# A change to a kernel

A Trainium2 kernel in Tile. Each change is traced through the code before it is run; then its result is given, and at the end why.

## The inputs

From the reference program:

~~~python
D_MODEL = 1024
BATCH = 1
SEQ = 256
DEPTH = 2
EPS = 1e-6
MLA_HEADS = 8
MLA_Q_LORA = 256
MLA_KV_LORA = 128
MLA_NOPE = 128
MLA_ROPE = 64
MLA_V = 128
MLA_QK = MLA_NOPE + MLA_ROPE
MLA_IN = MLA_Q_LORA + MLA_KV_LORA + MLA_ROPE
ROPE_THETA = 10000.0
Q_BLOCK = 128
MLSTM_HEADS = 8
MLSTM_V = D_MODEL // MLSTM_HEADS
MLSTM_QK = MLSTM_V // 2
MLSTM_QK_TOT = MLSTM_HEADS * MLSTM_QK
MLSTM_V_TOT = MLSTM_HEADS * MLSTM_V
MLSTM_IN = 2 * MLSTM_QK_TOT + MLSTM_V_TOT + D_MODEL + 2 * MLSTM_HEADS
MLSTM_CHUNK = 64
CONV_W = 4
GATE_CAP = 15.0
D_FF = 7 * D_MODEL // 2
N_EXPERTS = 8
TOP_K = 2
N_EVEN = (DEPTH + 1) // 2
N_ODD = DEPTH // 2
kernel_name = 'hybrid_mla_mlstm_moe_trunk'
~~~

The reference program's inputs, by name, type and shape:

~~~text
x: float32 [1, 256, 1024]
positions: int32 [1, 256]
norm_mix: float32 [2, 1024]
norm_ffn: float32 [2, 1024]
final_norm: float32 [1024]
mla_w_in: float32 [1, 1024, 448]
mla_q_norm: float32 [1, 256]
mla_w_qb: float32 [1, 256, 1536]
mla_kv_norm: float32 [1, 128]
mla_w_kvb: float32 [1, 128, 2048]
mla_w_out: float32 [1, 1024, 1024]
mlstm_w_in: float32 [1, 1024, 3088]
mlstm_conv_w: float32 [1, 4, 1024]
mlstm_conv_b: float32 [1, 1024]
mlstm_gate_b: float32 [1, 16]
mlstm_head_norm: float32 [1, 1024]
mlstm_w_out: float32 [1, 1024, 1024]
ffn_w_gate: float32 [1, 1024, 3584]
ffn_w_up: float32 [1, 1024, 3584]
ffn_w_down: float32 [1, 3584, 1024]
moe_router: float32 [1, 1024, 8]
moe_w_gate: float32 [1, 8, 1024, 3584]
moe_w_up: float32 [1, 8, 1024, 3584]
moe_w_down: float32 [1, 8, 3584, 1024]
~~~

## The kernel

This version passes the check below. Parts that the changes do not touch are left out, as marked.

~~~python
from contextlib import ExitStack
from functools import partial
import numpy as np
import concourse.bass as bass
import concourse.tile as tile
from concourse import mybir
from concourse.masks import make_identity
from concourse._compat import with_exitstack
F32 = mybir.dt.float32
F32R = mybir.dt.float32r
BF16 = mybir.dt.bfloat16
I32 = mybir.dt.int32
AF = mybir.ActivationFunctionType
OP = mybir.AluOpType
AX = mybir.AxisListType
P = 128
S = 256
NT = S // P
D = 1024
KB = D // P
EPS = 1e-6
HEADS = 8
Q_LORA, KV_LORA, NOPE, ROPE, VD = 256, 128, 128, 64, 128
QK = NOPE + ROPE
MLA_IN = Q_LORA + KV_LORA + ROPE
DFF = 3584
NCH = DFF // 512
NE = 8
MASKED = -1e30
SHIFT = 1000.0
TWO_PI = 6.283185307179586
NB_RAW = 9
NB_HI = 4
NB_LO = 4
AHEAD = 3
WARM1 = 0
PER = 1
POOL = 0
WARM2 = 2
FIRST = 2
SECOND = 3
T_LAG = 2
START0 = 5
START1 = 1
START2 = 6
START3 = 2
START4 = 4
EARLY = (4, 0, 0), (4, 0, 1), (0, 0, 0), (0, 0, 1)
def _parts_of_two_pi():
    parts, rest = [], TWO_PI
    for bits in (8, 8, 8):
        m, e = np.frexp(rest)
        piece = float(np.ldexp(np.floor(m * 2**bits), e - bits))
        parts.append(piece)
        rest -= piece
    parts.append(float(np.float32(rest)))
    return parts
@with_exitstack
def trunk(ctx: ExitStack, tc: tile.TileContext, out, rope_inv, x, positions, norm_mix, norm_ffn,
# ... lines 60 to 63 left out
    one = ctx.enter_context(tc.tile_pool(name="one", bufs=1))
    weights = ctx.enter_context(tc.tile_pool(name="weights", bufs=1))
    big = ctx.enter_context(tc.tile_pool(name="big", bufs=1))
    work = ctx.enter_context(tc.tile_pool(name="work", bufs=2))
    psum = ctx.enter_context(tc.tile_pool(name="psum", bufs=1, space=bass.MemoryType.PSUM))
    count = [0]
    def uniq(name):
        count[0] += 1
        return f"{name}_{count[0]}"
    def const(shape, dtype, name):
        return one.tile(shape, dtype, name=name, tag=name)
    def bigt(shape, dtype, name):
        return big.tile(shape, dtype, name=uniq(name), tag="big", bufs=6)
    SHARED = {"lat": "hid", "qr": "act", "rope_u": "ye_hi", "rope_v": "ye_lo", "pr": "act", "pT": "hid",
              "conv": "hid", "qks": "act", "y": "hid",
              "pack0": "hT_hi", "pack1": "hT_lo", "pack2": "ye_hi", "pos_i": "oh", "pos_f": "oh", "ang": "ohT", "turns": "ohT",
              "rows": "hT_hi", "rb": "oh", "g_rows": "oh", "nM": "ye_hi", "gr": "ohT", "Mr": "ohT"}
    def tmp(shape, dtype, name):
        tag = SHARED.get(name, name)
        return work.tile(shape, dtype, name=uniq(name), tag=tag, bufs={"act": 3, "junk": 1}.get(tag, 2))
    def ps(tag, shape, dtype=F32):
        return psum.tile(shape, dtype, name=uniq("ps_" + tag), tag=tag, bufs=4)
    def load(src, shape, key=None):
        if key in early:
            return early.pop(key)
        n = int(np.prod(shape[1:]))
        t = weights.tile([P, 2048], F32, name=uniq("raw"), tag="raw", bufs=NB_RAW)
        v = t[:, :n]
        if len(shape) == 3:
            v = v.rearrange("p (k c) -> p k c", k=shape[1])
        nc.sync.dma_start(v, src)
        return v
    early = {}
    held = []
    chores = []
    def load_early(src, key):
        early[key] = bigt([P] + list(src.shape[1:]), F32, "early")
        nc.gpsimd.dma_start(early[key], src)
    class Stream:
        def __init__(self):
            self.items, self.ready, self.later, self.at = [], [], [], 0
        def piece(self, src, shape, use, after=None, key=None):
            raw = []
            def get(j):
                if not raw:
                    raw.append(load(src, shape, key))
                v = raw[0]
                return split(v[:, 2 * j:2 * j + 2] if shape[1] == 4 else v[:, j])
            self.items.append((lambda: get(0), lambda w: use(0, w), None))
            self.items.append((lambda: get(1), lambda w: use(1, w), after))
        def fill(self, upto):
            while len(self.ready) < upto and self.at + len(self.ready) < len(self.items):
                self.ready.append(self.items[self.at + len(self.ready)][0]())
        def soon(self, n, f):
            self.later.append([n, f])
# ... lines 119 to 131 left out
    def split(v, sub=nc.vector):
        shape = list(v.shape)
        n = int(np.prod(shape[1:]))
        hi = weights.tile([P, 1024], F32R, name=uniq("whi"), tag="whi", bufs=NB_HI)[:, :n]
        lo = weights.tile([P, 1024], F32R, name=uniq("wlo"), tag="wlo", bufs=NB_LO)[:, :n]
        if len(shape) == 3:
            hi = hi.rearrange("p (k c) -> p k c", k=shape[1])
            lo = lo.rearrange("p (k c) -> p k c", k=shape[1])
        for _ in range(PER):
            if chores:
                chores.pop(0)()
        with ExitStack() as order:
            if held:
                for ins in held.pop(0):
                    order.enter_context(tc.issue_after(ins))
            nc.scalar.copy(hi, v)
            if sub:
                sub.tensor_sub(lo, v, hi.bitcast(F32))
        return hi, lo
    def mm3(o, l, r, start, stop):
        nc.tensor.matmul(o, l[0], r[0], start=start, stop=False)
        nc.tensor.matmul(o, l[0], r[1], start=False, stop=False)
        nc.tensor.matmul(o, l[1], r[0], start=False, stop=stop)
    def cols(w):
        return w.rearrange("(k p) c -> p k c", p=P)
    ident = const([P, P], F32, "ident")
    make_identity(nc, ident)
    xs = const([P, NT, D], F32, "xs")
# ... lines 160 to 162 left out
    PACKS = [("pack0", [(norm_mix[0:1].rearrange("l (b p) -> (l b) p", p=P), 8)]),
# ... lines 164 to 169 left out
    NCOL = 83
    COL_MIX0, COL_Q, COL_KV, COL_FFN, COL_MIX1, COL_CW, COL_CB, COL_HN = 0, 8, 10, 11, 27, 35, 67, 75
    packs = []
    def load_pack(i, queue):
        name, parts = PACKS[i]
        n = sum(rows for _, rows in parts)
        pack = tmp([n, P], F32, name)
        at_row = 0
        for src, rows in parts:
            queue.dma_start(pack[at_row:at_row + rows], src)
            at_row += rows
        packs.append((pack, n))
    load_pack(0, nc.scalar)
    pos_i = tmp([NT, P], I32, "pos_i")
    nc.gpsimd.dma_start(pos_i, positions.rearrange("o (b p) -> (o b) p", p=P))
    inv = const([P, ROPE // 2], F32, "inv")
    nc.scalar.dma_start(inv, rope_inv.to_broadcast([P, ROPE // 2]))
    raw_in = [load(cols(mla_w_in[0])[:, 4 * i:4 * i + 4], [P, 4, MLA_IN]) for i in range(2)]
    load_pack(1, nc.sync)
    raw_qb = [load(cols(mla_w_qb[0])[:, k], [P, HEADS * QK]) for k in range(2)]
    raw_kvb = load(mla_w_kvb[0], [P, HEADS * (NOPE + VD)])
    load_pack(2, nc.sync)
    gate_b = const([P, 2 * HEADS], F32, "gate_b")
    nc.gpsimd.dma_start(gate_b, mlstm_gate_b.to_broadcast([P, 2 * HEADS]))
    raw_g = const([P, KB, 2 * HEADS], F32, "raw_g")
    nc.sync.dma_start(raw_g, cols(mlstm_w_in[0])[:, :, 3072:3088])
    filler = const([P, 512], BF16, "filler")
    nc.vector.memset(filler, 1.0)
    def keep_warm(n):
        p = ps("b", [P, 512])
        for _ in range(n):
            nc.tensor.matmul(p, filler[:, :P], filler, start=True, stop=True)
    keep_warm(START0)
    identb = const([P, P], BF16, "identb")
    nc.gpsimd.tensor_copy(identb, ident)
    maskq = const([P, 3, P], BF16, "maskq")
    masks = const([P, 3, P], BF16, "masks")
    for m, sign in ((maskq, 1), (masks, -1)):
        nc.gpsimd.memset(m, 0.0)
        for b in (0, 2):
            nc.gpsimd.affine_select(out=m[:, b], in_=m[:, b], compare_op=OP.is_ge, fill=MASKED, base=0,
                                    pattern=[[-sign, P]], channel_multiplier=sign)
    upto = const([P, P], F32, "upto")
    nc.gpsimd.memset(upto, 1.0)
    nc.gpsimd.affine_select(out=upto, in_=upto, compare_op=OP.is_ge, fill=0.0, base=0,
                            pattern=[[1, P]], channel_multiplier=-1)
    ones = const([P, P], F32, "ones")
    nc.gpsimd.memset(ones, 1.0)
    beforeb = const([P, P], BF16, "beforeb")
    nc.gpsimd.memset(beforeb, 1.0)
    nc.gpsimd.affine_select(out=beforeb, in_=beforeb, compare_op=OP.is_gt, fill=0.0, base=0,
                            pattern=[[1, P]], channel_multiplier=-1)
    onesb = const([P, P], BF16, "onesb")
    nc.gpsimd.memset(onesb, 1.0)
    slots = const([P, S], F32, "slots")
    nc.gpsimd.iota(slots, pattern=[[1, S]], base=-int(SHIFT), channel_multiplier=0,
                   allow_small_or_imprecise_dtypes=True)
    earlier = const([P, NE, NE], F32, "earlier")
    nc.gpsimd.memset(earlier, 1.0)
    nc.gpsimd.affine_select(out=earlier, in_=earlier, compare_op=OP.is_gt, fill=0.0, base=0,
                            pattern=[[1, NE], [-1, NE]], channel_multiplier=0)
    R = 32 + HEADS
    gg = const([P, NT, R], F32, "gg")
# ... lines 233 to 238 left out
    def to_columns(i, c0):
        pack, n = packs[i]
        p = ps("b", [P, n])
        nc.tensor.transpose(p, pack, ident[:n, :n])
        nc.vector.tensor_copy(col[:, c0:c0 + n], p)
    def gain(i):
        return col[:, i:i + 1]
# ... lines 246 to 269 left out
    def rsqrt(ssq, scales, name):
        y, steps = rsqrt_steps(ssq, scales, name)
        for step in steps:
            step()
        return y
    def square_sum(src, acc):
        junk = tmp([P, 1024], BF16, "junk")[:, :int(np.prod(src.shape[1:]))]
        nc.scalar.activation(junk, src, AF.Square, accum_out=acc)
    class Turned:
        def __init__(self, gain0):
            self.gain0, self.p = gain0, {}
        def turn(self, b, h):
            for k in range(4 * h, 4 * h + 4):
                if b == 0 and k % 2 == 0:
                    self.p[k // 2] = ps("a", [P, 2, S])
                nc.tensor.transpose(self.p[k // 2][:, k % 2, b * P:(b + 1) * P], xs[:, b, k * P:(k + 1) * P], ident)
        def parts(self, h):
            if h == 0:
                self.pair = bigt([P, KB, S], F32R, "xT_hi"), bigt([P, KB, S], F32R, "xT_lo")
            for k in (4 * h, 4 * h + 2, 4 * h + 1, 4 * h + 3):
                last = gain_split(self.pair[0][:, k:k + 1], self.pair[1][:, k:k + 1], self.p[k // 2][:, k % 2:k % 2 + 1],
                           self.gain0 + k)
            held[:] = [[(), last], [(), held[-1] if held else (), last, last]][h]
        def done(self, b, h):
            if h == 1:
                for bb in range(NT):
                    self.turn(bb, b)
                self.parts(b)
            if (b, h) == (1, 1):
                self.ssq = tmp([P, NT], F32, "turned_s")
                for bb in range(NT):
                    square_sum(xs[:, bb], self.ssq[:, bb:bb + 1])
        def rsqrt(self, name):
            return rsqrt(self.ssq, [(0, NT, D)], name)
    def gain_split(hi, lo, t, i):
        n = t.shape[1]
        for j in range(n):
            first = nc.scalar.activation(hi[:, j], t[:, j], AF.Copy, scale=gain(i + j))
            second = nc.vector.scalar_tensor_tensor(lo[:, j], t[:, j], gain(i + j), hi[:, j].bitcast(F32),
                                                    op0=OP.mult, op1=OP.subtract)
        return first.ins, second.ins
    def tok(pair, k, b):
        return pair[0][:, k, b * P:(b + 1) * P], pair[1][:, k, b * P:(b + 1) * P]
    def at(pair, *idx):
        return pair[0][idx], pair[1][idx]
    def add_to_x(p, b, h):
        nc.vector.tensor_add(xs[:, b, h * 512:(h + 1) * 512], p, xs[:, b, h * 512:(h + 1) * 512])
    def in_order():
        return tc.manual_schedule(engines={nc.tensor.engine, nc.vector.engine, nc.scalar.engine})
    class Out:
        def __init__(self, w, done=None):
            self.w, self.done = w, done
            self.acc = {(b, h): ps("b", [P, 512]) for b in range(NT) for h in range(2)}
        def rows(self, i, pair, then=None):
            raw = load(cols(self.w)[:, 2 * i:2 * i + 2], [P, 2, D])
            wps = [split(raw[:, kk]) for kk in range(2)]
            if then:
                then()
            final = i == KB // 2 - 1
            order = [(kk, h, b) for kk in range(2) for h in range(2) for b in range(NT)]
            if final:
                order.sort(key=lambda o: o[1:])
            for kk, h, b in order:
                mm3(self.acc[b, h], tok(pair, kk, b), at(wps[kk], slice(None), slice(h * 512, h * 512 + 512)),
                    i + kk == 0, final and kk == 1)
                if final and kk == 1:
                    add_to_x(self.acc[b, h], b, h)
                    if self.done:
                        self.done(b, h)
    def rope_steps(dst, src, cb, sb, n, on=nc.vector):
        H = ROPE // 2
        cb = cb[:, None, :].to_broadcast([P, n, H])
        sb = sb[:, None, :].to_broadcast([P, n, H])
        steps = []
        for half, cu, cv, op in ((slice(0, H), cb, sb, on.tensor_sub), (slice(H, ROPE), sb, cb, on.tensor_add)):
            u = tmp([P, HEADS, H], F32, "rope_u")[:, :n]
            v = tmp([P, HEADS, H], F32, "rope_v")[:, :n]
            steps += [partial(on.tensor_mul, u, src[:, :, :H], cu),
                      partial(on.tensor_mul, v, src[:, :, H:], cv),
                      partial(op, dst[:, :, half], u, v)]
        return steps
    def rope(*args):
        for f in rope_steps(*args):
            f()
# ... lines 354 to 356 left out
    pos_f = tmp([NT, P], F32, "pos_f")
# ... lines 358 to 370 left out
    ang = tmp([P, NT, ROPE // 2], F32, "ang")
    turns = tmp([P, NT, ROPE // 2], F32, "turns")
# ... lines 373 to 378 left out
    for part in _parts_of_two_pi():
# ... lines 380 to 382 left out
    rx, more = rsqrt_steps(ssq, [(0, NT, D)], "mix0")
    steps += more
    def step(n=1):
        for _ in range(min(n, len(steps))):
            steps.pop(0)()
    aT = bigt([P, KB, S], F32R, "xT_hi"), bigt([P, KB, S], F32R, "xT_lo")
    def x_block(k):
        gain_split(aT[0][:, k:k + 1], aT[1][:, k:k + 1], x_p[k // 2][:, k % 2:k % 2 + 1], COL_MIX0 + k)
        step(2)
# ... lines 392 to 394 left out
    def in_split(i, sub=nc.vector):
        w = split(raw_in[i // 2][:, 2 * (i % 2):2 * (i % 2) + 2], sub)
        step(2)
        return w
    def in_products(i, w, b):
        for l, r in ((0, 0), (1, 0), (0, 1)):
            for kk in range(2):
                k = 2 * i + kk
                nc.tensor.matmul(proj[b][:, :MLA_IN], aT[l][:, k, b * P:(b + 1) * P], w[r][:, kk],
                                 start=k + l + r == 0, stop=k == KB - 1 and r == 1)
    def q_split(k, half, sub=nc.vector):
        return split(raw_qb[k][:, half * 4 * QK:(half + 1) * 4 * QK], sub)
    QSUB = nc.gpsimd, nc.gpsimd
# ... lines 408 to 420 left out
    nc.scalar.activation(cos, turns, AF.Sin, scale=-1.0, bias=half_pi)
# ... lines 422 to 430 left out
    def lat_squares(b):
        square_sum(proj[b][:, :Q_LORA], ssq[:, b:b + 1])
        square_sum(proj[b][:, Q_LORA:Q_LORA + KV_LORA], ssq[:, NT + b:NT + b + 1])
# ... lines 434 to 454 left out
    scale = QK ** -0.5
    cq = const([P, NT, 2, ROPE // 2], F32, "cq")
# ... lines 457 to 462 left out
    def lat_block(k):
        gain_split(cT_hi[:, k:k + 1], cT_lo[:, k:k + 1], lat_p[k % 2][:, k // 2:k // 2 + 1], COL_Q + k)
# ... lines 465 to 471 left out
    def q_rotary(wq4, b):
        p = ps("a", [P, 4, ROPE])
        for k in range(2):
            mm3(p, tok(cT, k, b), at(wq4[k], slice(None), slice(None), slice(NOPE, QK)), k == 0, k == 1)
        return p
    def by_head(wq):
        return [tuple(w.rearrange("p (h c) -> p h c", h=4) for w in wk) for wk in wq]
    qr_first = [q_rotary(by_head(wq_first), b) for b in range(NT)]
    rows = tmp([P, 2, S], F32, "rows")
# ... lines 481 to 494 left out
    def rotary_key():
        kr_p = ps("b", [P, S])
        for b in range(NT):
            kr = tmp([P, 2, ROPE], F32, "kr")
            cx = tmp([P, 2, ROPE // 2], F32, "cx")
            for i, table in enumerate((cos, sin)):
                nc.vector.tensor_scalar(cx[:, i], table[:, b], rx[:, b:b + 1], None, op0=OP.mult)
            rope(kr, lats[b][:, 384:].rearrange("p (n c) -> p n c", n=2), cx[:, 0], cx[:, 1], 2)
            nc.tensor.transpose(kr_p[:, b * P:(b + 1) * P], kr, ident)
        nc.scalar.copy(krT[:ROPE, 0], kr_p[:ROPE])
        nc.scalar.copy(krT[ROPE:, 1], kr_p[ROPE:])
    vt = bigt([P, NT, D], F32, "vt")
    probs, outs = [], []
    def attend(h, pr, q, k):
# ... lines 509 to 523 left out
        for b in range(NT):
            blk = slice(b, 2 * b + 1)
            nc.vector.tensor_scalar(pr[:, blk], pr[:, blk], sm[:, b:b + 1], None, op0=OP.mult)
    def heads_out(h2):
        o = ps("a", [P, 2, S])
        for j in range(2):
# ... lines 530 to 537 left out
        hi = tmp([P, 2, S], F32R, "hT_hi")
        lo = tmp([P, 2, S], F32R, "hT_lo")
# ... lines 540 to 586 left out
    out_mla = Out(mla_w_out[0], x_ffn.done)
    for h2 in range(HEADS // 2):
        if h2 >= 2:
            outs.append(heads_out(h2))
        if h2:
            out_mla.rows(h2 - 1, outs[h2 - 1])
    with in_order():
        out_mla.rows(HEADS // 2 - 1, outs[-1])
    def ffn_gains():
        gains = []
        for h in range(2):
            gains.append(tmp([P, 512], F32, ("ye_hi", "ye_lo")[h]))
            nc.gpsimd.dma_start(gains[h], norm_ffn[1:2, h * 512:(h + 1) * 512].to_broadcast([P, 512]))
        return gains
    def router_pair(g):
        t = bigt([P, 2, D], F32, "wr")
        nc.gpsimd.dma_start(t, router_rows[None, 2 * g:2 * g + 2].to_broadcast([P, 2, D]))
        return t
    def times_ffn_gain(t, gains):
        for h in range(2):
            part = slice(h * 512, (h + 1) * 512)
            nc.gpsimd.tensor_mul(t[:, :, part], t[:, :, part], gains[h][:, None, :].to_broadcast([P, 2, 512]))
    def dot(acc, a, b):
        junk = tmp([P, 1024], BF16, "junk")
        nc.vector.tensor_tensor_reduce(junk, a, b, 1.0, 0.0, OP.mult, OP.add, acc)
    wr = [router_pair(g) for g in range(NE // 2)]
    gains = ffn_gains()
    for t in wr:
        times_ffn_gain(t, gains)
    wo_wr = const([P, KB, NE], F32, "wo_wr")
    x_wr = const([P, NT, NE], F32, "x_wr")
    w_out_piece = {}
    def out_dot(k, e):
        if k % 2 == 0 and e == 0:
            w_out_piece[0] = load(cols(mlstm_w_out[0])[:, k:k + 2], [P, 2, D])
        dot(wo_wr[:, k, e:e + 1], w_out_piece[0][:, k % 2], wr[e // 2][:, e % 2])
    chores += [partial(out_dot, k, e) for k in range(KB) for e in range(NE)]
    class Chunk:
        def __init__(self, aT, r, nb, wg, wu, wd, c, down, before):
            self.nb, self.wd, self.c, self.down = nb, wd, c, down
            self.hid = []
            act = []
            for which, w in enumerate((wg, wu)):
                p = [ps("a", [P, 512]) for _ in range(nb)]
                for i in range(2):
                    raw = load(cols(w)[:, 4 * i:4 * i + 4, c * 512:(c + 1) * 512], [P, 4, 512])
                    for k2 in range(2):
                        wp = split(raw[:, 2 * k2:2 * k2 + 2])
                        for b in range(nb):
                            for kk in range(2):
                                k = 4 * i + 2 * k2 + kk
                                mm3(p[b], tok(aT, k, b), at(wp, slice(None), kk), k == 0, k == KB - 1)
                for b in range(nb):
                    if which == 0:
                        a = tmp([P, 512], F32, "act")
                        nc.scalar.activation(a, p[b], AF.Silu, scale=r[:, b:b + 1])
                        act.append(a)
                    else:
                        hid = tmp([P, 512], F32, "hid")
                        nc.vector.scalar_tensor_tensor(hid, p[b], r[:, b:b + 1], act[b], op0=OP.mult, op1=OP.mult)
                        self.hid.append(hid)
                if which == 0 and before:
                    before.transposed()
        def transposed(self, tags=("hT_hi", "hT_lo")):
            self.parts = parts = []
            for b in range(self.nb):
                t = ps("a", [P, 4, P])
                for j in range(4):
                    nc.tensor.transpose(t[:, j], self.hid[b][:, j * P:(j + 1) * P], ident)
                hi = tmp([P, 4, P], F32R, tags[0])
                lo = tmp([P, 4, P], F32R, tags[1])
                nc.scalar.copy(hi, t)
                nc.vector.tensor_sub(lo, t, hi.bitcast(F32))
                parts.append((hi, lo))
        def finish(self, i):
            k = 4 * self.c + 2 * i
            raw = load(cols(self.wd)[:, k:k + 2], [P, 2, D])
            self.down(self.c, i, self.parts, [split(raw[:, kk]) for kk in range(2)])
# ... lines 665 to 667 left out
    x_mix = Turned(COL_MIX1)
    def dense_down(c, i, parts, wps):
        final = c == NCH - 1 and i == 1
        order = [(kk, h, b) for kk in range(2) for h in range(2) for b in range(NT)]
        if final:
            order.sort(key=lambda o: o[1:])
        for kk, h, b in order:
# ... lines 675 to 682 left out
    last = None
    for c in range(NCH):
        ch = Chunk(aT, r, NT, ffn_w_gate[0], ffn_w_up[0], ffn_w_down[0], c, dense_down, last)
        if last:
# ... lines 687 to 689 left out
            last.finish(1)
        last = ch
    last.finish(0)
    with in_order():
        last.finish(1)
    while chores:
        chores.pop(0)()
    aT = x_mix.pair
    w1 = mlstm_w_in[0]
    wg = weights.tile([P, KB, 2, 2 * HEADS], F32R, name=uniq("whi"), tag="whi", bufs=NB_HI)
    nc.scalar.copy(wg[:, :, 0], raw_g)
    nc.vector.tensor_sub(wg[:, :, 1], raw_g, wg[:, :, 0].bitcast(F32))
    qk = bigt([P, KB, S], F32, "qk")
    def by_channel(piece):
        p2 = [ps("a", [P, 2, S]) for _ in range(2)]
        for i in range(2):
            raw = load(cols(w1)[:, 4 * i:4 * i + 4, piece * 512:(piece + 1) * 512], [P, 4, 512])
            for k2 in range(2):
                wp = split(raw[:, 2 * k2:2 * k2 + 2])
                for j in range(4):
                    for kk in range(2):
                        k = 4 * i + 2 * k2 + kk
                        mm3(p2[j // 2][:, j % 2], at(wp, slice(None), kk, slice(j * P, (j + 1) * P)),
                            at(aT, slice(None), k), k == 0 and j % 2 == 0, k == KB - 1 and j % 2 == 1)
        return p2
    def convolved(c, p):
        src = tmp([P, S], F32, "qks")
        nc.vector.tensor_mul(src, p, rb)
        cv = tmp([P, S], F32, "conv")
        nc.scalar.activation(cv, src, AF.Identity, scale=gain(COL_CW + 3 * 8 + c), bias=gain(COL_CB + c))
        on = nc.vector
        for d in range(1, 4):
            on.scalar_tensor_tensor(cv[:, d:], src[:, :S - d], gain(COL_CW + (3 - d) * 8 + c), cv[:, d:],
                                    op0=OP.mult, op1=OP.add)
        nc.scalar.activation(qk[:, c], cv, AF.Silu)
    def x_dot(b, e):
        dot(x_wr[:, b, e:e + 1], xs[:, b], wr[e // 2][:, e % 2])
    gains = ffn_gains()
    def again(g):
        wr[g] = router_pair(g)
        times_ffn_gain(wr[g], gains)
    chores += [partial(x_dot, b, e) for e in range(4) for b in range(NT)]
    chores[4:4] = [partial(again, 2)]
    chores += [partial(again, 3)]
    chores += [partial(x_dot, b, e) for e in range(4, 8) for b in range(NT)]
    pq = by_channel(0)
    rx = x_mix.rsqrt("mix1")
    rb_p = ps("b", [P, S])
    for b in range(NT):
        nc.tensor.matmul(rb_p[:, b * P:(b + 1) * P], rx[:, b:b + 1].to_broadcast([P, P]), ident, start=True, stop=True)
    rb = tmp([P, S], F32, "rb")
    nc.scalar.copy(rb, rb_p)
    G = 2 * HEADS
    rows_p = ps("b", [2 * G, S])
# ... lines 744 to 747 left out
    g_rows = tmp([2 * G, S], F32, "g_rows")
# ... lines 749 to 757 left out
    nc.scalar.activation(gl, gl, AF.Tanh, scale=1.0 / 15.0)
# ... lines 759 to 773 left out
    gr = tmp([R, S], F32, "gr")
    nc.vector.tensor_copy(gr, gp)
    Mr = tmp([R, S], F32, "Mr")
    nc.vector.tensor_tensor_scan(Mr, gr, gr, 0.0, op0=OP.max, op1=OP.max)
    nM = tmp([R, 3, P], F32R, "nM")
# ... lines 779 to 791 left out
    pq = by_channel(1)
    def by_token(c0):
        pv = [ps("a", [P, 512]) for _ in range(NT)]
        for i in range(2):
            raw = load(cols(w1)[:, 4 * i:4 * i + 4, c0:c0 + 512], [P, 4, 512])
            for k2 in range(2):
                wp = split(raw[:, 2 * k2:2 * k2 + 2])
                for b in range(NT):
                    for kk in range(2):
                        k = 4 * i + 2 * k2 + kk
                        mm3(pv[b], tok(aT, k, b), at(wp, slice(None), kk), k == 0, k == KB - 1)
        return pv
    while chores:
        chores.pop(0)()
    wo_pair = const([P, KB, 2, NE], F32R, "wo_pair")
    nc.scalar.copy(wo_pair[:, :, 0], wo_wr)
    nc.vector.tensor_sub(wo_pair[:, :, 1], wo_wr, wo_pair[:, :, 0].bitcast(F32))
    vx = bigt([P, NT, HEADS, VD + 1], F32, "vx")
    nc.gpsimd.memset(vx[:, :, :, VD:], 1.0)
    for piece in range(2):
        pv = by_token(1024 + piece * 512)
        if piece == 0:
            for c in range(4):
                convolved(4 + c, pq[c // 2][:, c % 2])
        else:
            nc.scalar.activation(floor, floor, AF.Exp)
        for b in range(NT):
            nc.scalar.activation(vx[:, b, 4 * piece:4 * piece + 4, :VD], pv[b].rearrange("p (h c) -> p h c", h=4),
                                 AF.Copy, scale=rx[:, b:b + 1])
    wts = [bigt([P, 4, 3, P], F32, "wts") for _ in range(2)]
    for h in range(HEADS):
        e = ps("b", [P, 3, P])
        ef = e.rearrange("p a c -> p (a c)")
        nc.tensor.matmul(ef, identb, masks.rearrange("p a c -> p (a c)"), start=True, stop=False)
        nc.tensor.matmul(ef, pick[:, h:h + 1].to_broadcast([R, P]), nM.rearrange("p a c -> p (a c)"),
                         start=False, stop=True)
        ex = tmp([P, 3, P], F32, "pr")
        nc.scalar.activation(ex[:, 0:2], e[:, 0:2], AF.Exp, bias=gg[:, 0, h:h + 1])
        nc.scalar.activation(ex[:, 2], e[:, 2], AF.Exp, bias=gg[:, 1, h:h + 1])
        s = ps("b", [P, 3, P])
        part = slice((h % 2) * 64, (h % 2) * 64 + 64)
# ... lines 833 to 839 left out
    for h in range(HEADS):
# ... lines 841 to 850 left out
        hm.append(wt[:, 0:2])
        nc.vector.tensor_copy(hm[h], n[:, :, :VD])
    nc.vector.reciprocal(den, den)
    nc.vector.tensor_mul(hsq, hsq, den)
    nc.vector.tensor_mul(hsq, hsq, den)
    r = rsqrt(hsq, [(0, NT * HEADS, VD)], "head")
    nc.vector.tensor_mul(r, r, den)
    og = bigt([P, NT, D], F32, "og")
    for piece in range(2):
        pv = by_token(2048 + piece * 512)
        for b in range(NT):
            nc.scalar.activation(og[:, b, piece * 512:(piece + 1) * 512], pv[b], AF.Sigmoid, scale=rx[:, b:b + 1])
    for e, c, i in EARLY[:3]:
        load_early(cols(moe_w_down[0, e])[:, 4 * c + 2 * i:4 * c + 2 * i + 2], (e, c, i))
    x_gain = bigt([P, NT, D], F32, "x_gain")
    ssq_h = const([P, 2, NT], F32, "ssq_h")
    lg = const([P, NT, NE], F32, "lg")
    gt = const([P, NT, NE, NE], F32, "gt")
    eq = const([P, NT, NE, NE], F32, "eq")
    rank = const([P, NT, NE], F32, "rank")
    sel = const([P, NT, NE], BF16, "sel")
    slot = const([P, NT, NE], F32, "slot")
    gains = ffn_gains()
    def times_gain(b, h):
        part = slice(h * 512, (h + 1) * 512)
        nc.vector.tensor_mul(x_gain[:, b, part], xs[:, b, part], gains[h])
    def square(b, h):
        square_sum(xs[:, b, h * 512:(h + 1) * 512], ssq_h[:, h, b:b + 1])
    def compare():
        full = [P, NE, NE]
        for b in range(NT):
            other = lg[:, b][:, None, :].to_broadcast(full)
            mine = lg[:, b][:, :, None].to_broadcast(full)
            nc.vector.tensor_tensor(gt[:, b], other, mine, op=OP.is_gt)
            nc.vector.tensor_tensor(eq[:, b], other, mine, op=OP.is_equal)
            nc.vector.tensor_mul(eq[:, b], eq[:, b], earlier)
        nc.vector.tensor_add(gt, gt, eq)
        nc.vector.tensor_reduce(rank, gt, axis=AX.X, op=OP.add)
        nc.vector.tensor_scalar(sel, rank, 2.0, None, op0=OP.is_lt)
    l_rows = ps("a", [2 * NE, S])
    def logit_rows(i, pair):
        for j in range(2):
            k = 2 * i + j
            for n in range(2):
                nc.tensor.matmul(l_rows, wo_pair[:, k].rearrange("p a e -> p (a e)"), pair[n][:, j],
                                 start=k + n == 0, stop=k == KB - 1 and n == 1)
    def logit_copy():
        l_sb.append(tmp([2 * NE, S], F32, "g_rows"))
        nc.scalar.copy(l_sb[0], l_rows)
    l_sb, l_p, pp = [], [], []
    def logits():
        l_p.append(ps("a", [P, NT, 2, NE]))
        for b in range(NT):
            nc.tensor.transpose(l_p[0][:, b].rearrange("p a c -> p (a c)"), l_sb[0][:, b * P:(b + 1) * P],
                                ident[:2 * NE, :2 * NE])
        nc.vector.tensor_add(lg, x_wr, l_p[0][:, :, 0])
        nc.vector.tensor_add(lg, lg, l_p[0][:, :, 1])
        compare()
    def places():
        pp.append(ps("a", [P, 3, NE]))
        p = pp[0]
        nc.tensor.matmul(p[:, 0], beforeb, sel[:, 0], start=True, stop=True)
        nc.tensor.matmul(p[:, 1], onesb, sel[:, 0], start=True, stop=False)
        nc.tensor.matmul(p[:, 1], beforeb, sel[:, 1], start=False, stop=True)
        nc.tensor.matmul(p[:, 2], onesb, sel[:, 0], start=True, stop=False)
        nc.tensor.matmul(p[:, 2], onesb, sel[:, 1], start=False, stop=True)
        nc.vector.scalar_tensor_tensor(slot, sel, -SHIFT, p[:, 0:2], op0=OP.mult, op1=OP.add)
        ohs.append(one_hot(0, 0))
    ohs = []
    def one_hot(e, base):
        oh = tmp([P, NT, P], F32, "oh")
        for b in range(NT):
            nc.vector.tensor_scalar(oh[:, b], slots[:, base:base + P], slot[:, b, e:e + 1], None, op0=OP.is_equal)
        return oh
    def to_experts(b, h):
        times_gain(b, h)
        square(b, h)
        (logits, places, None, None)[2 * h + b] and (logits, places, None, None)[2 * h + b]()
    out_mlstm = Out(mlstm_w_out[0], to_experts)
    before = None
    for h2 in range(HEADS // 2):
        t = ps("a", [P, 2, S])
        y = tmp([P, 2, NT, VD], F32, "y")
        for j in range(2):
            h = 2 * h2 + j
            for b in range(NT):
                nc.vector.scalar_tensor_tensor(y[:, j, b], hm[h][:, b], r[:, 2 * h + b:2 * h + b + 1],
                                               og[:, b, h * VD:(h + 1) * VD], op0=OP.mult, op1=OP.mult)
                nc.tensor.transpose(t[:, j, b * P:(b + 1) * P], y[:, j, b], ident)
        hi = tmp([P, 2, S], F32R, "hT_hi")
        lo = tmp([P, 2, S], F32R, "hT_lo")
        gain_split(hi, lo, t, COL_HN + 2 * h2)
        if before:
            out_mlstm.rows(h2 - 1, before)
        before = hi, lo
        logit_rows(h2, before)
    tokens, act, hid, hT, acc, frow = {}, {}, {}, {}, {}, []
    def expert_chunk(e, c):
        chunk = slice(c * 512, (c + 1) * 512)
        for w, after in ((moe_w_gate, gated), (moe_w_up, upped)):
            p = []
            for i in range(2):
                moe.piece(cols(w[0, e])[:, 4 * i:4 * i + 4, chunk], [P, 4, 512], partial(inner, e, i, p),
                          partial(after, e, c, p) if i else None)
    def inner(e, i, p, j, w):
        if i + j == 0:
            p.append(ps("a", [P, 512]))
        xg = tokens[e][0]
        for kk in range(2):
            k = 4 * i + 2 * j + kk
            mm3(p[0], (xg[:, 0, k], xg[:, 1, k]), at(w, slice(None), kk), k == 0, k == KB - 1)
    def gated(e, c, p):
        act[e, c] = tmp([P, 512], F32, "act")
        nc.scalar.activation(act[e, c], p[0], AF.Silu, scale=tokens[e][2])
        if c == 3 and e + 1 < NE:
            oh = one_hot(e + 1, 0)
            pair = bigt([P, 2, KB, P], F32R, "xg")
            for k4 in range(2):
                moe.soon(2 + 2 * k4, partial(gather, oh, pair, k4))
            moe.soon(6, lambda: tokens.update({e + 1: (pair, by_slot(oh, F32R), scales(oh))}))
        elif c == 3:
            frow.append(bigt([P, D], F32, "frow"))
            nc.gpsimd.dma_start(frow[0], final_norm[None, :].to_broadcast([P, D]))
# ... lines 974 to 976 left out
        def transposed():
            t = ps("a", [P, 4, P])
            for j in range(4):
                nc.tensor.transpose(t[:, j], h[:, j * P:(j + 1) * P], ident)
            hi = tmp([P, 4, P], F32R, "hT_hi")
            lo = tmp([P, 4, P], F32R, "hT_lo")
            nc.scalar.copy(hi, t)
            nc.vector.tensor_sub(lo, t, hi.bitcast(F32))
            hT[e, c] = hi, lo
        moe.soon(T_LAG, transposed)
    def expert_down(e, c):
        for i in range(2):
            moe.piece(cols(moe_w_down[0, e])[:, 4 * c + 2 * i:4 * c + 2 * i + 2], [P, 2, D], partial(outer, e, c, i),
                      partial(summed, e) if i and c == NCH - 1 else None, (e, c, i))
    def outer(e, c, i, j, w):
        k = 2 * i + j
        for h in range(2):
            if c + k == 0:
                acc[h] = ps("b", [P, 512])
            mm3(acc[h], at(hT[e, c], slice(None), k), at(w, slice(None), slice(h * 512, h * 512 + 512)),
                c + k == 0, c == NCH - 1 and k == 3)
# ... lines 998 to 1013 left out
    def scatter(e, h, b, ye):
        ohT = tokens[e][1]
        p = ps("b", [P, 512])
        for n, part in enumerate(ye):
            nc.tensor.matmul(p, ohT[:, b * P:(b + 1) * P], part, start=n == 0, stop=n == 1)
        xo = xs[:, b, h * 512:(h + 1) * 512]
        nc.vector.scalar_tensor_tensor(xo, p, cw[:, b, e:e + 1], xo, op0=OP.mult, op1=OP.add)
    moe = Stream()
    for e in range(NE):
        for c in range(NCH):
            expert_chunk(e, c)
            if e + c:
                expert_down(*((e, c - 1) if c else (e - 1, NCH - 1)))
    expert_down(NE - 1, NCH - 1)
    for e, c, i in EARLY[3:]:
        load_early(cols(moe_w_down[0, e])[:, 4 * c + 2 * i:4 * c + 2 * i + 2], (e, c, i))
    region = ExitStack()
    region.enter_context(in_order())
    logit_copy()
    out_mlstm.rows(HEADS // 2 - 1, before, partial(moe.fill, FIRST))
    is1 = const([P, NT, NE], F32, "is1")
    is2 = const([P, NT, NE], F32, "is2")
    top = const([P, 2, NT], F32, "top")
    tt = const([P, NT, NE], F32, "tt")
    cw = const([P, NT, NE], F32, "cw")
    most = const([P, 1], F32, "most")
    over = const([1, 1], I32, "over")
    def two_best():
        nc.vector.tensor_scalar(is2, rank, 1.0, None, op0=OP.is_equal)
        nc.vector.tensor_reduce(top[:, 0], lg, axis=AX.X, op=OP.max)
        nc.vector.tensor_mul(tt, lg, is2)
        nc.vector.tensor_reduce(most, pp[0][:, 2], axis=AX.X, op=OP.max)
        nc.vector.tensor_reduce(top[:, 1], tt, axis=AX.X, op=OP.add)
    def their_weights():
        nc.vector.tensor_sub(top[:, 1], top[:, 1], top[:, 0])
        nc.vector.tensor_scalar(is1, rank, 0.0, None, op0=OP.is_equal)
        nc.vector.tensor_scalar(over, most[0:1], float(P), None, op0=OP.is_gt)
        nc.vector.tensor_mul(top[:, 1], top[:, 1], r)
        nc.scalar.activation(top[:, 0], top[:, 1], AF.Sigmoid, scale=-1.0)
        nc.scalar.activation(top[:, 1], top[:, 1], AF.Sigmoid)
    def combine_weights():
        for b in range(NT):
            nc.vector.tensor_scalar(cw[:, b], is1[:, b], top[:, 0, b:b + 1], None, op0=OP.mult)
        for b in range(NT):
            nc.vector.scalar_tensor_tensor(cw[:, b], is2[:, b], top[:, 1, b:b + 1], cw[:, b], op0=OP.mult, op1=OP.add)
    def by_slot(oh, dtype):
        ohT = tmp([P, S], dtype, "ohT")
        t = ps("a", [P, S])
        for b in range(NT):
            nc.tensor.transpose(t[:, b * P:(b + 1) * P], oh[:, b], ident)
        nc.scalar.copy(ohT, t)
        return ohT
    def scales(oh):
        p = ps("a", [P, 1])
        for b in range(NT):
            nc.tensor.matmul(p, oh[:, b], r[:, b:b + 1], start=b == 0, stop=b == NT - 1)
        scale = tmp([P, 1], F32, "scale")
        nc.vector.tensor_copy(scale, p)
        return scale
    def gathered(oh, k4):
        t = ps("a", [P, 4, P])
        for b in range(NT):
            for j in range(4):
                k = 4 * k4 + j
                nc.tensor.matmul(t[:, j], x_gain[:, b, k * P:(k + 1) * P], oh[:, b],
                                 start=b + j == 0, stop=b == NT - 1 and j == 3)
        return t
    def gather(oh, pair, k4):
        t = gathered(oh, k4)
        hi, lo = pair[:, 0, 4 * k4:4 * k4 + 4], pair[:, 1, 4 * k4:4 * k4 + 4]
        nc.scalar.copy(hi, t)
        nc.vector.tensor_sub(lo, t, hi.bitcast(F32))
    oh = ohs[0]
# ... lines 1087 to 1090 left out
    pair = bigt([P, 2, KB, P], F32R, "xg")
# ... lines 1092 to 1146 left out
        for h, part in enumerate(halves):
# ... lines 1148 to 1154 left out
        for part in halves:
            nc.sync.dma_start(ov[:, b, part], xg[:, b, part])
_INS = ["x", "positions", "norm_mix", "norm_ffn", "final_norm", "mla_w_in", "mla_q_norm", "mla_w_qb",
# ... lines 1158 to 1160 left out
def kernel(**inputs):
# ... lines 1162 to 1167 left out
    args = {"rope_inv": nc.dram_tensor("rope_inv_dram", inv.shape, F32, kind="ExternalInput").ap()}
    for name in _INS:
        a = np.ascontiguousarray(inputs[name])
        arrays[f"{name}_dram"] = a
        args[name] = nc.dram_tensor(f"{name}_dram", a.shape, mybir.dt.from_np(a.dtype), kind="ExternalInput").ap()
    rows = np.ascontiguousarray(np.swapaxes(inputs["moe_router"][0], 0, 1))
    arrays["router_rows_dram"] = rows
    args["router_rows"] = nc.dram_tensor("router_rows_dram", rows.shape, F32, kind="ExternalInput").ap()
    args["out"] = nc.dram_tensor("out_dram", (1, S, D), F32, kind="ExternalOutput").ap()
# ... lines 1177 to 1181 left out
~~~

## The check

Each version is built for the chip and then run in the instruction-level simulator with its race detector on. The run must end, and the outputs must be finite and agree with the reference within bounds. A version can fail by a data race, a semaphore race, a deadlock, NaN or inf, wrong values, a read of memory that it has not written, or a refusal by the build. The simulator fills memory that was never written with NaN and refuses most reads of bytes that still belong to an earlier tile. Tile gives a tile its slot at its first write; tiles of one tag take their slots in the order in which the code first writes them, while other ready work may be reordered; a deadlock over slots is found when the kernel is built. The race detector takes semaphore waits and drains, with what follows from them, as order. Queue order serves between TensorE's matmuls and transposes, except in the row-tile case below; on another engine it does not order a compute instruction's write after an earlier compute instruction's read, whatever the distance. It also counts as data races, when nothing orders them, two engines on one PSUM bank and 32-partition quadrant, reads included; two matmuls from different row tiles of one tiling mode into one bank and quadrant; and two Pool instructions in which different Q7 cores both read or both write the same 16 partitions, the cores being counted from each operand's start partition. A wait on an engine's compute instruction covers its earlier compute instructions. Most reads of SBUF or PSUM bytes last written under another tensor's name are refused, padding included.

## Change 1, to the kernel above

~~~diff
--- before.py
+++ after.py
@@ -29,12 +29,15 @@
 MASKED = -1e30
 SHIFT = 1000.0
 TWO_PI = 6.283185307179586
-NB_RAW = 9
+NB_RAW = 10
 NB_HI = 4
 NB_LO = 4
 AHEAD = 3
 WARM1 = 0
 PER = 1
+AT0 = 4
+AT1 = 6
+AT2 = 4
 POOL = 0
 WARM2 = 2
 FIRST = 2
@@ -45,7 +48,7 @@
 START2 = 6
 START3 = 2
 START4 = 4
-EARLY = (4, 0, 0), (4, 0, 1), (0, 0, 0), (0, 0, 1)
+EARLY = (4, 0, 0), (4, 0, 1), (0, 1, 1), (6, 0, 0)
 def _parts_of_two_pi():
     parts, rest = [], TWO_PI
     for bits in (8, 8, 8):
@@ -76,11 +79,11 @@
         return big.tile(shape, dtype, name=uniq(name), tag="big", bufs=6)
     SHARED = {"lat": "hid", "qr": "act", "rope_u": "ye_hi", "rope_v": "ye_lo", "pr": "act", "pT": "hid",
               "conv": "hid", "qks": "act", "y": "hid",
-              "pack0": "hT_hi", "pack1": "hT_lo", "pack2": "ye_hi", "pos_i": "oh", "pos_f": "oh", "ang": "ohT", "turns": "ohT",
-              "rows": "hT_hi", "rb": "oh", "g_rows": "oh", "nM": "ye_hi", "gr": "ohT", "Mr": "ohT"}
+              "pack0": "hT_hi", "pack1": "hT_lo", "pack2": "ye_hi", "pos_i": "oh", "pos_f": "slots", "ang": "ohT", "turns": "ohT",
+              "gt": "oh", "eq": "ohT", "raw_g": "ohT", "rg": "ohT", "kr": "ohT", "cx": "oh", "rows": "hT_hi", "rb": "slots", "g_rows": "oh", "nM": "ye_hi", "gr": "ohT", "Mr": "ohT"}
     def tmp(shape, dtype, name):
         tag = SHARED.get(name, name)
-        return work.tile(shape, dtype, name=uniq(name), tag=tag, bufs={"act": 3, "junk": 1}.get(tag, 2))
+        return work.tile(shape, dtype, name=uniq(name), tag=tag, bufs={"junk": 1, "oh": 1, "slots": 1}.get(tag, 2))
     def ps(tag, shape, dtype=F32):
         return psum.tile(shape, dtype, name=uniq("ps_" + tag), tag=tag, bufs=4)
     def load(src, shape, key=None):
@@ -191,14 +194,12 @@
     load_pack(2, nc.sync)
     gate_b = const([P, 2 * HEADS], F32, "gate_b")
     nc.gpsimd.dma_start(gate_b, mlstm_gate_b.to_broadcast([P, 2 * HEADS]))
-    raw_g = const([P, KB, 2 * HEADS], F32, "raw_g")
-    nc.sync.dma_start(raw_g, cols(mlstm_w_in[0])[:, :, 3072:3088])
-    filler = const([P, 512], BF16, "filler")
-    nc.vector.memset(filler, 1.0)
+    onesb = const([P, P], BF16, "onesb")
+    nc.vector.memset(onesb, 1.0)
     def keep_warm(n):
         p = ps("b", [P, 512])
         for _ in range(n):
-            nc.tensor.matmul(p, filler[:, :P], filler, start=True, stop=True)
+            nc.tensor.matmul(p, onesb, onesb[:, None, :].to_broadcast([P, 4, P]), start=True, stop=True)
     keep_warm(START0)
     identb = const([P, P], BF16, "identb")
     nc.gpsimd.tensor_copy(identb, ident)
@@ -219,11 +220,6 @@
     nc.gpsimd.memset(beforeb, 1.0)
     nc.gpsimd.affine_select(out=beforeb, in_=beforeb, compare_op=OP.is_gt, fill=0.0, base=0,
                             pattern=[[1, P]], channel_multiplier=-1)
-    onesb = const([P, P], BF16, "onesb")
-    nc.gpsimd.memset(onesb, 1.0)
-    slots = const([P, S], F32, "slots")
-    nc.gpsimd.iota(slots, pattern=[[1, S]], base=-int(SHIFT), channel_multiplier=0,
-                   allow_small_or_imprecise_dtypes=True)
     earlier = const([P, NE, NE], F32, "earlier")
     nc.gpsimd.memset(earlier, 1.0)
     nc.gpsimd.affine_select(out=earlier, in_=earlier, compare_op=OP.is_gt, fill=0.0, base=0,
@@ -320,16 +316,18 @@
         def __init__(self, w, done=None):
             self.w, self.done = w, done
             self.acc = {(b, h): ps("b", [P, 512]) for b in range(NT) for h in range(2)}
-        def rows(self, i, pair, then=None):
+        def weights(self, i):
             raw = load(cols(self.w)[:, 2 * i:2 * i + 2], [P, 2, D])
-            wps = [split(raw[:, kk]) for kk in range(2)]
-            if then:
-                then()
+            return [split(raw[:, kk]) for kk in range(2)]
+        def rows(self, i, pair, wps=None, between={}):
+            wps = wps or self.weights(i)
             final = i == KB // 2 - 1
             order = [(kk, h, b) for kk in range(2) for h in range(2) for b in range(NT)]
             if final:
                 order.sort(key=lambda o: o[1:])
-            for kk, h, b in order:
+            for n, (kk, h, b) in enumerate(order):
+                if n in between:
+                    between[n]()
                 mm3(self.acc[b, h], tok(pair, kk, b), at(wps[kk], slice(None), slice(h * 512, h * 512 + 512)),
                     i + kk == 0, final and kk == 1)
                 if final and kk == 1:
@@ -592,34 +590,34 @@
             out_mla.rows(h2 - 1, outs[h2 - 1])
     with in_order():
         out_mla.rows(HEADS // 2 - 1, outs[-1])
-    def ffn_gains():
-        gains = []
-        for h in range(2):
-            gains.append(tmp([P, 512], F32, ("ye_hi", "ye_lo")[h]))
-            nc.gpsimd.dma_start(gains[h], norm_ffn[1:2, h * 512:(h + 1) * 512].to_broadcast([P, 512]))
-        return gains
+    rows_at = ctx.enter_context(tc.tile_pool(name="rows_at", bufs=1, space=bass.MemoryType.DRAM))
+    gain_router = rows_at.tile([NE, D], F32, name="gain_router")
+    rg = tmp([NE * KB, 2, P], F32, "rg")
+    nc.gpsimd.dma_start(rg[:, 0], router_rows.rearrange("e (k q) -> (e k) q", q=P))
+    for e in range(NE):
+        nc.gpsimd.dma_start(rg[e * KB:(e + 1) * KB, 1], norm_ffn[1].rearrange("(k q) -> k q", q=P))
+    nc.gpsimd.tensor_mul(rg[:, 0], rg[:, 0], rg[:, 1])
+    nc.gpsimd.dma_start(gain_router.rearrange("e (k q) -> (e k) q", q=P), rg[:, 0])
     def router_pair(g):
-        t = bigt([P, 2, D], F32, "wr")
-        nc.gpsimd.dma_start(t, router_rows[None, 2 * g:2 * g + 2].to_broadcast([P, 2, D]))
-        return t
-    def times_ffn_gain(t, gains):
-        for h in range(2):
-            part = slice(h * 512, (h + 1) * 512)
-            nc.gpsimd.tensor_mul(t[:, :, part], t[:, :, part], gains[h][:, None, :].to_broadcast([P, 2, 512]))
+        return gain_router[None, 2 * g:2 * g + 2].to_broadcast([P, 2, D])
     def dot(acc, a, b):
         junk = tmp([P, 1024], BF16, "junk")
         nc.vector.tensor_tensor_reduce(junk, a, b, 1.0, 0.0, OP.mult, OP.add, acc)
-    wr = [router_pair(g) for g in range(NE // 2)]
-    gains = ffn_gains()
-    for t in wr:
-        times_ffn_gain(t, gains)
-    wo_wr = const([P, KB, NE], F32, "wo_wr")
+    wr = []
+    for g in range(NE // 2):
+        wr.append(bigt([P, 2, D], F32, "wr"))
+        nc.gpsimd.dma_start(wr[g], router_pair(g))
+    wo_wr = one.tile([P, KB, NE], F32, name="wo_wr", tag="maskq")
     x_wr = const([P, NT, NE], F32, "x_wr")
-    w_out_piece = {}
+    piece = []
     def out_dot(k, e):
         if k % 2 == 0 and e == 0:
-            w_out_piece[0] = load(cols(mlstm_w_out[0])[:, k:k + 2], [P, 2, D])
-        dot(wo_wr[:, k, e:e + 1], w_out_piece[0][:, k % 2], wr[e // 2][:, e % 2])
+            piece[:] = [load(cols(mlstm_w_out[0])[:, k:k + 2], [P, 2, D])]
+        dot(wo_wr[:, k, e:e + 1], piece[0][:, k % 2], wr[e // 2][:, e % 2])
+    def x_dot(b, e):
+        if e % 2 == 0 and b == 0:
+            piece[:] = [load(router_pair(e // 2), [P, 2, D])]
+        dot(x_wr[:, b, e:e + 1], xs[:, b], piece[0][:, e % 2])
     chores += [partial(out_dot, k, e) for k in range(KB) for e in range(NE)]
     class Chunk:
         def __init__(self, aT, r, nb, wg, wu, wd, c, down, before):
@@ -696,6 +694,8 @@
         chores.pop(0)()
     aT = x_mix.pair
     w1 = mlstm_w_in[0]
+    raw_g = tmp([P, KB, 2 * HEADS], F32, "raw_g")
+    nc.gpsimd.dma_start(raw_g, cols(w1)[:, :, 3072:3088])
     wg = weights.tile([P, KB, 2, 2 * HEADS], F32R, name=uniq("whi"), tag="whi", bufs=NB_HI)
     nc.scalar.copy(wg[:, :, 0], raw_g)
     nc.vector.tensor_sub(wg[:, :, 1], raw_g, wg[:, :, 0].bitcast(F32))
@@ -722,16 +722,6 @@
             on.scalar_tensor_tensor(cv[:, d:], src[:, :S - d], gain(COL_CW + (3 - d) * 8 + c), cv[:, d:],
                                     op0=OP.mult, op1=OP.add)
         nc.scalar.activation(qk[:, c], cv, AF.Silu)
-    def x_dot(b, e):
-        dot(x_wr[:, b, e:e + 1], xs[:, b], wr[e // 2][:, e % 2])
-    gains = ffn_gains()
-    def again(g):
-        wr[g] = router_pair(g)
-        times_ffn_gain(wr[g], gains)
-    chores += [partial(x_dot, b, e) for e in range(4) for b in range(NT)]
-    chores[4:4] = [partial(again, 2)]
-    chores += [partial(again, 3)]
-    chores += [partial(x_dot, b, e) for e in range(4, 8) for b in range(NT)]
     pq = by_channel(0)
     rx = x_mix.rsqrt("mix1")
     rb_p = ps("b", [P, S])
@@ -801,22 +791,21 @@
                         k = 4 * i + 2 * k2 + kk
                         mm3(pv[b], tok(aT, k, b), at(wp, slice(None), kk), k == 0, k == KB - 1)
         return pv
-    while chores:
-        chores.pop(0)()
-    wo_pair = const([P, KB, 2, NE], F32R, "wo_pair")
+    wo_pair = one.tile([P, KB, 2, NE], F32R, name="wo_pair", tag="cq")
     nc.scalar.copy(wo_pair[:, :, 0], wo_wr)
     nc.vector.tensor_sub(wo_pair[:, :, 1], wo_wr, wo_pair[:, :, 0].bitcast(F32))
     vx = bigt([P, NT, HEADS, VD + 1], F32, "vx")
     nc.gpsimd.memset(vx[:, :, :, VD:], 1.0)
-    for piece in range(2):
-        pv = by_token(1024 + piece * 512)
-        if piece == 0:
+    for piece_of_v in range(2):
+        pv = by_token(1024 + piece_of_v * 512)
+        if piece_of_v == 0:
             for c in range(4):
                 convolved(4 + c, pq[c // 2][:, c % 2])
+            chores += [partial(x_dot, b, e) for e in range(NE) for b in range(NT)]
         else:
             nc.scalar.activation(floor, floor, AF.Exp)
         for b in range(NT):
-            nc.scalar.activation(vx[:, b, 4 * piece:4 * piece + 4, :VD], pv[b].rearrange("p (h c) -> p h c", h=4),
+            nc.scalar.activation(vx[:, b, 4 * piece_of_v:4 * piece_of_v + 4, :VD], pv[b].rearrange("p (h c) -> p h c", h=4),
                                  AF.Copy, scale=rx[:, b:b + 1])
     wts = [bigt([P, 4, 3, P], F32, "wts") for _ in range(2)]
     for h in range(HEADS):
@@ -856,21 +845,27 @@
     r = rsqrt(hsq, [(0, NT * HEADS, VD)], "head")
     nc.vector.tensor_mul(r, r, den)
     og = bigt([P, NT, D], F32, "og")
-    for piece in range(2):
-        pv = by_token(2048 + piece * 512)
-        for b in range(NT):
-            nc.scalar.activation(og[:, b, piece * 512:(piece + 1) * 512], pv[b], AF.Sigmoid, scale=rx[:, b:b + 1])
+    for h in range(2):
+        pv = by_token(2048 + h * 512)
+        for b in range(NT):
+            nc.scalar.activation(og[:, b, h * 512:(h + 1) * 512], pv[b], AF.Sigmoid, scale=rx[:, b:b + 1])
     for e, c, i in EARLY[:3]:
         load_early(cols(moe_w_down[0, e])[:, 4 * c + 2 * i:4 * c + 2 * i + 2], (e, c, i))
     x_gain = bigt([P, NT, D], F32, "x_gain")
     ssq_h = const([P, 2, NT], F32, "ssq_h")
     lg = const([P, NT, NE], F32, "lg")
-    gt = const([P, NT, NE, NE], F32, "gt")
-    eq = const([P, NT, NE, NE], F32, "eq")
+    gt = tmp([P, NT, NE, NE], F32, "gt")
+    eq = tmp([P, NT, NE, NE], F32, "eq")
     rank = const([P, NT, NE], F32, "rank")
     sel = const([P, NT, NE], BF16, "sel")
     slot = const([P, NT, NE], F32, "slot")
-    gains = ffn_gains()
+    slots = tmp([P, S], F32, "slots")
+    nc.gpsimd.iota(slots, pattern=[[1, S]], base=-int(SHIFT), channel_multiplier=0,
+                   allow_small_or_imprecise_dtypes=True)
+    gains = []
+    for h in range(2):
+        gains.append(tmp([P, 512], F32, ("ye_hi", "ye_lo")[h]))
+        nc.gpsimd.dma_start(gains[h], norm_ffn[1:2, h * 512:(h + 1) * 512].to_broadcast([P, 512]))
     def times_gain(b, h):
         part = slice(h * 512, (h + 1) * 512)
         nc.vector.tensor_mul(x_gain[:, b, part], xs[:, b, part], gains[h])
@@ -894,7 +889,8 @@
             for n in range(2):
                 nc.tensor.matmul(l_rows, wo_pair[:, k].rearrange("p a e -> p (a e)"), pair[n][:, j],
                                  start=k + n == 0, stop=k == KB - 1 and n == 1)
-    def logit_copy():
+        if i < HEADS // 2 - 1:
+            return
         l_sb.append(tmp([2 * NE, S], F32, "g_rows"))
         nc.scalar.copy(l_sb[0], l_rows)
     l_sb, l_p, pp = [], [], []
@@ -925,9 +921,8 @@
     def to_experts(b, h):
         times_gain(b, h)
         square(b, h)
-        (logits, places, None, None)[2 * h + b] and (logits, places, None, None)[2 * h + b]()
     out_mlstm = Out(mlstm_w_out[0], to_experts)
-    before = None
+    ys = []
     for h2 in range(HEADS // 2):
         t = ps("a", [P, 2, S])
         y = tmp([P, 2, NT, VD], F32, "y")
@@ -940,10 +935,11 @@
         hi = tmp([P, 2, S], F32R, "hT_hi")
         lo = tmp([P, 2, S], F32R, "hT_lo")
         gain_split(hi, lo, t, COL_HN + 2 * h2)
-        if before:
-            out_mlstm.rows(h2 - 1, before)
-        before = hi, lo
-        logit_rows(h2, before)
+        ys.append((hi, lo))
+        if h2 < HEADS // 2 - 1:
+            logit_rows(h2, ys[h2])
+        if 0 < h2 < HEADS // 2 - 1:
+            out_mlstm.rows(h2 - 1, ys[h2 - 1])
     tokens, act, hid, hT, acc, frow = {}, {}, {}, {}, {}, []
     def expert_chunk(e, c):
         chunk = slice(c * 512, (c + 1) * 512)
@@ -1029,8 +1025,11 @@
         load_early(cols(moe_w_down[0, e])[:, 4 * c + 2 * i:4 * c + 2 * i + 2], (e, c, i))
     region = ExitStack()
     region.enter_context(in_order())
-    logit_copy()
-    out_mlstm.rows(HEADS // 2 - 1, before, partial(moe.fill, FIRST))
+    nearly = out_mlstm.weights(HEADS // 2 - 2)
+    last = out_mlstm.weights(HEADS // 2 - 1)
+    moe.fill(FIRST)
+    out_mlstm.rows(HEADS // 2 - 2, ys[-2], nearly, {AT0: partial(logit_rows, HEADS // 2 - 1, ys[-1]), AT1: logits})
+    out_mlstm.rows(HEADS // 2 - 1, ys[-1], last, {AT2: places})
     is1 = const([P, NT, NE], F32, "is1")
     is2 = const([P, NT, NE], F32, "is2")
     top = const([P, 2, NT], F32, "top")
~~~

### Trace

1. The diff, hunk by hunk.
   - Constants: `NB_RAW` goes 9 to 10; `AT0, AT1, AT2 = 4, 6, 4` are new; `EARLY` names other pieces. `NB_HI = NB_LO = 4` and `FIRST = 2` stay.
   - `SHARED` and `tmp`: gt, eq, raw_g, rg, kr, cx move onto "oh"/"ohT"; pos_f and rb move to "slots"; "act" falls to 2 buffers, "oh" to 1, "slots" has 1.
   - `filler` goes; `onesb` is memset earlier on Vector and feeds `keep_warm`. The `slots` const goes.
   - `Out`: `weights` is split out of `rows`, which gains `wps` and `between`.
   - Router: the gain product goes through a DRAM tile `gain_router`; `wo_wr` takes tag "maskq"; `x_dot` loads its rows.
   - `raw_g` loads later; `wo_pair` takes tag "cq"; the x_dot chores come later and the flush loop goes; loop variables are renamed; `slots` iota and gains move.
   - `logit_rows` takes in the copy; `to_experts` loses logits/places; the h2 loop keeps `ys` and leaves out `rows(2)`.
   - Region: both last weights, then `moe.fill(FIRST)`, then rows 2 and 3 with inserted work.

2. `keep_warm`: `onesb[:, None, :].to_broadcast([P, 4, P])` is 512 bf16 moving columns into a [128,512] fp32 tile, one 2 KiB bank. The memset precedes `keep_warm(START0)`, and places reads the same name later. Legal and written.

3. SBUF space. Raw grows 8192 B per partition. Saved: act 2048, oh 1024, gt 512, eq 512, raw_g 512, filler 1024, wo_wr 256, wo_pair 512, and kr/cx up to 1536; `slots` stays 1024. The net is a few hundred bytes. Tiles on left-out lines prevent a total, so this gives no finding.

4. Reused const tags. maskq is 3·128·2 = 768 B, wo_wr 8·8·4 = 256 B. cq is 2·2·32·4 = 512 B, wo_pair 8·2·8·4 = 512 B. Both successors are first written after the attention code, and all 64 columns of wo_wr come from 8·8 `out_dot` calls, any left over being flushed by `while chores` before mLSTM. Sizes fit.

5. Does `gain_router` get read before it is written? rg holds 64 partitions × 2 × 128 fp32. Its rows come by one DMA and the gains by eight DMAs of 8 partitions each. The Pool multiply writes rg[:, 0] in place, then the DMA stores all 64 rows as [8,1024]. It is a pool tile, so Tile tracks the later `dma_start(wr[g], router_pair(g))` against that store. This closes it.

6. Are the x_dot chores finished without the removed flush? There are 16, one per split. Splits after they are queued: `by_token` for v piece 1 gives 4, og gives 8, rows(0) 2, rows(1) 2: exactly 16. The pair load falls at e even, b 0, and serves four dots. x_wr is complete before `logits`, and the dots precede `add_to_x` in code. Closed.

7. Tag "oh" with one buffer: pos_i, cx, cx, g_rows, l_sb, gt, one_hot. l_sb's last readers are the transposes in `logits`; gt is first written in `compare`, after them; the one_hot in `places` follows the last read of gt. "slots": pos_f, rb (last read by `convolved(4 + c)`), then the iota. No circular need here. With "act" at 2, Chunk holds two at most; attention's use lies partly in left-out lines and is not judged.

8. hT_hi/hT_lo, two buffers: ys[2] is written after rows(0) and logit_rows(0) were issued, ys[3] after rows(1) and logit_rows(1). ys[2] and ys[3] then stay alive. PSUM "a": t0, l_rows, t1, t2, t3 reuse t0's slot; l_p and pp take freed ones. These fit.

9. "big", six slots: x_gain, four early tiles and the first xg make six. (0,1,1) is split before gated(0,3), so xg for expert 1 gets a slot. Fine.

10. Now the weight slots in the region. `region.enter_context(in_order())` keeps the code's order on Tensor, Vector and Scalar. Then:
   - `nearly = out_mlstm.weights(2)`: 2 splits, whi slots 1 and 2.
   - `last = out_mlstm.weights(3)`: 2 splits, whi slots 3 and 4.
   - `moe.fill(FIRST)`: `while len(self.ready) < upto` with ready empty gives get(0) and get(1), each one `split`: whi tiles 5 and 6.

   `NB_HI = 4`. Before the change the region held 2 + 2 = 4. Now it asks for 6, so 5 and 6 wait for releases of nearly[0] and nearly[1].

11. Is that wait merely a delay? Run rows(2), not final, order kk, h, b: n = 0..3 use wps[0], n = 4..7 use wps[1].
   - Tile 5 (fill's first `nc.scalar.copy(hi, v)`) needs nearly[0], free after the matmuls of n = 3. Nothing before that on Tensor needs a later Scalar instruction. It proceeds.
   - Tile 6 (fill's second copy) needs nearly[1], free only after the matmuls of n = 7. last[0] and last[1] are freed later still, in rows(3).
   - At n = 4 `logit_rows(3)` puts out its matmuls and then `nc.scalar.copy(l_sb[0], l_rows)`. On Scalar this stands behind fill's second copy.
   - At n = 6, ahead of that trip's mm3, `logits` puts transposes of `l_sb[0]` on Tensor.

12. Join the ends. The transposes at n = 6 wait for the l_sb copy. The l_sb copy stands on Scalar after the copy into tile 6. That copy waits for nearly[1]'s slot. The slot waits for the matmuls of n = 6 and n = 7, which stand on Tensor after the transposes. Each waits for the next, in a ring. The lo side has the same shape on Vector: the second `tensor_sub` needs nearly's second wlo slot.

13. Could anything open the ring? Another free whi slot (all four are live: nearly twice, last twice), the l_sb copy moving ahead of the fill's copy on Scalar, or the matmuls of n = 6 and n = 7 moving ahead of the transposes on Tensor. Scalar and Tensor are named in `in_order`, and tiles of one tag are first written in code order. Raw slots are no help, since the shortage is in whi/wlo. `chores` is empty, so no chore alters the order. The Trainium skill's overview of the architecture says engines run separate streams joined only by semaphores, so a ring of such waits never clears itself.

14. Weighing. Steps 2 to 9 leave no fault in printed lines. Steps 10 to 12 give a ring that is certain if the manual order holds on Scalar and Tensor, met when slots are assigned at build. The forecast is a deadlock over the weight slots. The remaining doubt is how strictly the manual order binds.

Verdict before the run: it deadlocks (chance of passing: 10 in 100).

### Result

The version deadlocked.

~~~text
DeadlockException: Deadlock detected!
Tile whi_849_4029 (needed by I-4031, InstTensorCopy from kernel.py::150) is waiting for a slot of tag 'whi' of pool 'weights' (bufs=4); all of that tag's slots are held by whi_839_4009, whi_842_4015, whi_844_4019, whi_847_4025.
Tile raw_928_4418 (needed by I-4419, InstDMACopy from kernel.py::97) is waiting for a slot of tag 'raw' of pool 'weights' (bufs=10); all of that tag's slots are held by raw_846_4023, raw_863_4155, raw_876_4210, raw_881_4242, raw_888_4267, raw_893_4289, raw_900_4314, raw_908_4345, raw_915_4370, raw_920_4392.
If the tiles on a line above must be live at the same time, raise bufs= for their tag or give some of them another tag.
  line 1176, in kernel: with tile.TileContext(nc) as tc:
~~~

## Trying a fix

Steps 10 to 12 found this: whi_849_4029 is the first fill copy, and whi_839_4009, whi_842_4015, whi_844_4019, whi_847_4025 are the halves of nearly and last. raw_928_4418 waits behind it. The fill must follow the l_sb copy, so it moves between the two rows calls.

~~~diff
--- before.py
+++ after.py
@@ -1028,6 +1028,6 @@
     nearly = out_mlstm.weights(HEADS // 2 - 2)
     last = out_mlstm.weights(HEADS // 2 - 1)
+    out_mlstm.rows(HEADS // 2 - 2, ys[-2], nearly, {AT0: partial(logit_rows, HEADS // 2 - 1, ys[-1]), AT1: logits})
     moe.fill(FIRST)
-    out_mlstm.rows(HEADS // 2 - 2, ys[-2], nearly, {AT0: partial(logit_rows, HEADS // 2 - 1, ys[-1]), AT1: logits})
     out_mlstm.rows(HEADS // 2 - 1, ys[-1], last, {AT2: places})
     is1 = const([P, NT, NE], F32, "is1")
~~~

Four split pairs now precede `rows` for pair 2. Its matmuls, the l_sb copy and the transposes need no further slot, and both pairs of nearly are free before the fill's copies come up. The fill then holds two slots beside last, four in all, as in the passing version. No space is added. The remaining risk is a fault that the deadlock hid: the retagged tiles, or the single "oh" buffer in left-out lines. Chance of passing: 77 in 100.

The patched version passed the check.

The run confirms that moving `moe.fill(FIRST)` ends the deadlock for the check; the patched version was not run on a chip. "whi_849_4029 is the first fill copy" is false: it is the second, whi_847 the first, and nearly[0] holds nothing. "need no further slot" holds for `whi` and `wlo`, not for every tag: the l_sb copy takes a slot of "oh" and the transposes one of PSUM "a". "free before the fill's copies come up" holds in code order only: on Scalar the fill's second copy can come up before the matmuls of n = 7 have freed nearly[1], but it then only waits, since those matmuls need nothing queued behind it. "must" is too strong: `logits` could move into the last `rows`. Given up: filling before pair 2's matmuls.

## Why change 1 failed

Slots of a tag are first written in code order, and `in_order()` fixes the order on Tensor, Vector and Scalar, so the matmuls that free a slot may not stand behind work that needs an instruction queued, on one of these engines, after the write that waits for that slot. The rule comes from the check's text and the code. Before the change, `logit_copy()` came ahead of the splits, and the region asked for 2 + 2 `whi` tiles before the matmuls.

On a chip. The build stops while the instructions are being ordered, so no program exists and nothing reaches a chip.

The trace in hindsight. The forecast was right. Steps 10 and 11 and the hi ring of step 12 decided it, and the run bears them out.

Step 12 adds a false claim: "The lo side has the same shape on Vector". The second `tensor_sub` does wait for nearly's second `wlo` slot. But the transposes at n = 6 wait for `nc.scalar.copy(l_sb[0], l_rows)` on Scalar, and no Vector instruction behind that `tensor_sub` is needed before n = 7. The lo shortage alone closes no ring.

Step 13's "all four are live: nearly twice, last twice" is wrong for the moment of the stop. By step 11 nearly[0] has given up its slot, and fill's first tile is the fourth holder.

Step 14's doubt about how strictly the manual order binds is settled by the stop. Step 3 left its total open, and step 7 left attention's use of "act" unjudged because lines are left out; the patched version passed with both as the change has them.

To carry over. When splits are hoisted or prefetched inside a manually ordered region, count the tag's live tiles against its buffers. Then check whether the matmuls that free a slot stand behind something that needs an instruction queued after the waiting write.
